# A change to a kernel

A Trainium2 kernel in raw Bass. Each change is traced through the code before it is run; then its result is given, and at the end why.

## The inputs

From the reference program:

~~~python
D_MODEL = 1024
BATCH = 1
SEQ = 512
DEPTH = 2
MLA_HEADS = 8
MLA_NOPE = 64
MLA_ROPE = 32
MLA_V = 64
MLA_Q_RANK = 256
MLA_KV_RANK = 128
ROPE_BASE = 10000.0
Q_BLOCK = 128
POS_MAX_OFFSET = 4096
MLSTM_HEADS = 4
MLSTM_DH = 64
MLSTM_CHUNK = 64
M_INIT = -1e30
SSD_HEADS = 4
SSD_HEADDIM = 64
SSD_GROUPS = 2
SSD_HPG = SSD_HEADS // SSD_GROUPS
SSD_STATE = 128
SSD_CONV = 5
SSD_CHUNK = 128
MLA_OUT = MLA_HEADS * MLA_V
MLSTM_W = MLSTM_HEADS * MLSTM_DH
SSD_INNER = SSD_HEADS * SSD_HEADDIM
MIX_WIDTH = MLA_OUT + MLSTM_W + SSD_INNER
SSD_CONV_DIM = SSD_INNER + 2 * SSD_GROUPS * SSD_STATE
IN_SIZES = (MLA_Q_RANK, MLA_KV_RANK, MLA_ROPE,
            MLSTM_W, MLSTM_W, MLSTM_W, MLSTM_W, 4 * MLSTM_HEADS,
            SSD_INNER, SSD_CONV_DIM, 2 * SSD_HEADS)
IN_WIDTH = sum(IN_SIZES)
N_GROUPS = 4
EXPERTS_PER_GROUP = 4
N_EXPERTS = N_GROUPS * EXPERTS_PER_GROUP
TOP_K = 2
D_EXPERT = 256
DEEPNORM_ALPHA = (2 * DEPTH) ** 0.25
DEEPNORM_BETA = (8 * DEPTH) ** -0.25
def setup_inputs(seed=0):
    out = dict(first_inputs(seed))
    for name, value in second_inputs(seed + 1).items():
        if name != "x":
            out[name + "_2"] = value
    return out
def setup_inputs(seed=0):
    import zlib
    import numpy as np
    out = dict(_drawn_inputs(seed))
    spreads = {}
    factors = {'mla_q_norm': 8.0,
     'mla_kv_norm': 8.0,
     'mlstm_norm': 6.533,
     'ssd_conv_b': 3.964,
     'ssd_d': 8.0,
     'ssd_norm': 4.462,
     'router_group_b': 5.733,
     'router_expert_b': 7.81}
    for name, (base, spread) in spreads.items():
        noise = np.random.default_rng([zlib.crc32(name.encode()), seed]).standard_normal(out[name].shape)
        drawn = base * np.exp(spread * noise) if base else spread * noise
        out[name] = __import__('jax').numpy.asarray(drawn.astype(out[name].dtype))
    for name, factor in factors.items():
        out[name] = (out[name] * factor).astype(out[name].dtype)
    return out
~~~

## The kernel

This version passes the check below. Parts that the changes do not touch are left out, as marked.

~~~python
from contextlib import ExitStack, contextmanager
import numpy as np
import concourse.bass as bass
from concourse import mybir
F32 = mybir.dt.float32
F32R = mybir.dt.float32r
I32 = mybir.dt.int32
ALU = mybir.AluOpType
ACT = mybir.ActivationFunctionType
AX = mybir.AxisListType.X
P = 128
S = 512
T = S // P
D = 1024
KD = D // P
DEPTH = 2
BANK = 512
# ... lines 18 to 20 left out
MLA_H, NOPE, ROPE, MLA_V = 8, 64, 32, 64
QK = NOPE + ROPE
Q_RANK, KV_RANK = 256, 128
ML_H, ML_D = 4, 64
SSD_H, SSD_P, SSD_G, SSD_N, CONV = 4, 64, 2, 128, 5
# ... lines 26 to 28 left out
KR = CKV + KV_RANK
# ... lines 30 to 32 left out
MO = MV + ML_H * ML_D
MG = MO + ML_H * ML_D
# ... lines 35 to 37 left out
SDT = XBC + NXBC
IN1 = SDT + 2 * SSD_H
CC = NXBC // P
GROUPS, PER_GROUP = 4, 4
EXPERTS = GROUPS * PER_GROUP
NR = GROUPS + EXPERTS
# ... lines 44 to 46 left out
F_CH = 256
# ... lines 48 to 52 left out
B_MQ, B_MK, B_MV, B_DQ, B_DK, B_DV, B_SQ, B_SK, B_SV, B_IQ, B_IK, B_IW, IN2 = np.cumsum(
# ... lines 54 to 63 left out
class Env:
    def __init__(self, nc):
        self.nc, self.ctx, self.sems = nc, None, {}
    def sem(self, stage, name):
        key = f"{stage}_{name}"
        if key not in self.sems:
            self.sems[key] = self.ctx.enter_context(self.nc.semaphore(key))
        return self.sems[key]
    @contextmanager
    def semaphores(self):
# ... lines 74 to 79 stand in the diff
class Link:
    def __init__(self, eng, sem):
        self.eng, self.sem, self.n = eng, sem, 0
    def __call__(self, ins):
        ins.then_inc(self.sem, 1)
        self.n += 1
        self.eng.wait_ge(self.sem, self.n)
def per_tile(ap, width):
    return ap.unsqueeze(2).to_broadcast([ap.shape[0], ap.shape[1], width])
class WeightStream:
    RAW, SPLIT, UNIT = 3, 2, 2048
    def __init__(self, env, ctx):
        self.nc, self.env, self.sources, self.sent = env.nc, env, [], 0
        self.hi_split = self.lo_split = 0
        def sem(name):
            return ctx.enter_context(env.nc.semaphore(f"stream_{name}"))
        self.loaded = [sem(f"loaded{s}") for s in range(self.RAW)]
        self.hi_ready, self.lo_ready, self.used = sem("hi_ready"), sem("lo_ready"), sem("used")
        self.kept = {}
    def add(self, packed_units, units):
        at = 0
# ... lines 101 to 109 left out
    def load(self, sp, upto):
        for u in range(self.sent, min(upto, len(self.sources))):
            if u >= self.RAW:
                sp.wait_ge(self.lo_ready, u - self.RAW + 1)
            sp.dma_start(self.views(u, self.env.raw[:, u % self.RAW]), self.sources[u]
                         ).then_inc(self.loaded[u % self.RAW], 16)
            self.sent = u + 1
    def load_early(self, sp, units, loaded):
        for u in units:
            sp.dma_start(self.views(u, self.env.raw[:, u % self.RAW]), self.sources[u]).then_inc(loaded, 16)
# ... lines 120 to 131 left out
    def split_hi(self, act, u):
# ... lines 133 to 135 left out
        act.wait_ge(self.loaded[u % self.RAW], 16 * (u // self.RAW + 1))
        if u >= self.SPLIT and u not in self.kept:
            act.wait_ge(self.used, u - self.SPLIT + 1)
        n = int(np.prod(self.sources[u].shape[1:]))
        self.nc.scalar.activation(self.split_tiles(u)[0][:, 0:n], self.env.raw[:, u % self.RAW, 0:n], ACT.Copy
                                  ).then_inc(self.hi_ready, 1)
# ... lines 142 to 146 left out
    def make_lo(self, eng, u):
        eng.wait_ge(self.hi_ready, u + 1)
# ... lines 149 to 165 left out
def transpose_stage(env, stage, jobs, ahead=None):
    nc, ps, ident = env.nc, env.ps, env.ident
    pairs = isinstance(jobs[0][1], tuple)
    turned = env.sem(stage, "turned")
    act_copied, dve_copied = env.sem(stage, "act_copied"), env.sem(stage, "dve_copied")
    with nc.Block() as block:
# ... lines 172 to 188 left out
        def _(act):
            if ahead is not None:
                env.stream.split_hi(act, ahead)
            for i in range(0, len(jobs), 1 if pairs else 2):
                src, dst, scale = bank(act, i)
# ... lines 194 to 196 left out
        def _(dve):
            for i in range(0 if pairs else 1, len(jobs), 1 if pairs else 2):
                src, dst, scale = bank(dve, i)
# ... lines 200 to 209 left out
                else:
                    ins = nc.vector.tensor_scalar(dst, src, scale, None, ALU.mult)
                ins.then_inc(dve_copied, 1)
        if ahead is not None:
            @block.sync
            def _(sp):
                env.stream.load(sp, ahead + env.stream.RAW + 1)
            @block.gpsimd
            def _(pool):
                env.stream.split_lo(pool, ahead)
def weight_units(name, K, first, last, width=BANK, rows=4 * P):
    return [(name, r, min(r + rows, K), c, min(c + width, last))
            for c in range(first, last, width) for r in range(0, K, rows)]
class Entry:
    def __init__(self, env, ctx, stage, x, xt, landing=None, rows=None, gain=None, rms=False, x_loaded=None):
# ... lines 225 to 240 stand in the diff
        return self.xt[n][:, 4 * b:4 * b + 4, t * P:(t + 1) * P]
    def wide(self, x):
        return x.rearrange("p (i c) -> p i c", i=2)
    def sync(self, sp, early):
        stream = self.env.stream
        for u in early:
            sp.sem_inc(stream.loaded[u % stream.RAW], 16)
# ... lines 248 to 258 stand in the diff
            pe.wait_ge(self.normed, t + 1)
        if self.x_loaded:
            pe.wait_ge(self.x_loaded[t], 16)
        for b in range(2):
            if t >= 2:
                pe.wait_ge(self.lo_done, 2 * (t - 2) + b + 1)
            for j in range(4):
# ... lines 266 to 295 left out
    def rms_root(self, act, t):
        nc = self.env.nc
        if self.rows:
            act.wait_ge(self.normed, t + 1)
# ... lines 300 to 304 left out
    def scalar(self, act):
# ... lines 306 to 313 left out
        for t in range(T):
            if t:
                self.hi(act, t - 1)
            act.wait_ge(self.mean_ready, t + 1)
            nc.scalar.activation(self.landing(t), self.x[:, t, :], ACT.Square, bias=self.mean[:, t:t + 1],
                                 accum_out=self.var[:, t:t + 1]).then_inc(self.squared, 1)
            act.wait_ge(self.squared, t + 1)
            nc.scalar.activation(self.rs[:, t:t + 1], self.var[:, t:t + 1], ACT.Sqrt, scale=1.0 / D, bias=self.env.eps5
                                 ).then_inc(self.rooted, 1)
# ... lines 323 to 330 left out
    def centre(self, v, t):
        x, half = self.x[:, t, :], self.half[:, t, :]
        v.wait_ge(self.rows_loaded[t], 16)
        v.scalar_tensor_tensor(out=x, in0=half, scalar=1.0, in1=self.landing(t), op0=ALU.mult, op1=ALU.add,
                               accum_out=self.sums[:, t:t + 1]).then_inc(self.summed, 1)
# ... lines 336 to 368 left out
def x_transposes(env, src, dst, scale=None):
    return [([src[:, t, k * P:(k + 1) * P] for t in range(T)], dst[:, k, :],
             None if scale is None else scale[:, k:k + 1]) for k in range(KD)]
def pair_transposes(src, pair, scale=None):
# ... lines 373 to 390 left out
        half = local.enter_context(nc.sbuf_tensor("rope_half", [P, T, ROPE // 2], F32, allow_name_mangling=True))
# ... lines 392 to 528 left out
def first_layer_units(base=0):
# ... lines 530 to 532 left out
    first_out = base + len(units)
    units += weight_units("w_out", D, 0, D)
    return units, jobs, first_uq, first_out
def first_projection_stage(env, entry, early_units, jobs, proj, vec, convw, gates, dt, cols, cqt, xc, scratch, room):
    nc, ps, ident, stream, xt = env.nc, env.ps, env.ident, env.stream, entry.xt
# ... lines 538 to 543 left out
     roots, latent_scaled, latent_turned, latent_hi, scanned, turned_back, z_gated, step) = (env.sem("proj1", n) for n in names)
# ... lines 545 to 564 left out
    with ExitStack() as local:
        def tile(name, *shape):
            return local.enter_context(nc.sbuf_tensor(f"gates_{name}", [P, *shape], F32, allow_name_mangling=True))
        early_room = room.rearrange("p (i t c) -> p i t c", i=5, t=T)
        pre, e, u, one, ln = (early_room[:, i] for i in range(5))
# ... lines 570 to 574 left out
        with nc.Block() as blk:
# ... lines 576 to 683 left out
            def _(dve):
# ... lines 685 to 729 left out
                for i, (c, w, _) in enumerate(latents):
                    for t in range(T):
                        src = proj[:, t, c:c + w]
# ... lines 733 to 765 left out
def mla_project_stage(env, first, cqt, proj, cos, sin, tables, q_nope, k_nope, q_rope, k_rope, k_wide, rotated, v, o_gate, o_gain):
# ... lines 767 to 775 left out
    with nc.Block() as block:
# ... lines 777 to 825 left out
        def _(dve):
# ... lines 827 to 831 left out
            src = proj[:, :, KR:KR + ROPE].unsqueeze(2).to_broadcast([P, T, P // ROPE, ROPE])
# ... lines 833 to 846 left out
def mla_attention_stage(env, q_nope, k_nope, q_rope, k_rope, v, yt, prefetch):
# ... lines 848 to 854 left out
    with ExitStack() as local:
        def tile(name, *shape):
            return local.enter_context(nc.sbuf_tensor(f"mla_{name}", [P, *shape], F32, allow_name_mangling=True))
# ... lines 858 to 863 left out
        with nc.Block() as block:
# ... lines 865 to 868 left out
            def _(pe):
                for i in range(N + 3):
                    if i < N:
# ... lines 872 to 875 left out
                        for h in range(2):
                            rows = slice(h * NOPE, (h + 1) * NOPE)
                            nc.tensor.matmul(score(i, h), q_nope[p][rows, q], k_nope[p][rows, :], start=True, stop=False)
                        for h in range(2):
                            m, r = divmod((2 * p + h) * ROPE, P)
                            rows = slice(r, r + ROPE)
# ... lines 882 to 1106 left out
class MixerEnd:
# ... lines 1108 to 1110 left out
    def __init__(self, env, proj, vec, h_sum, y_ssd, first_out):
        self.env, self.proj, self.vec, self.h_sum, self.y_ssd = env, proj, vec, h_sum, y_ssd
        self.first_out = first_out
        names = ("gated", "squared", "times_gain", "variances", "roots", "inverse", "scaled")
        (self.gated, self.squared, self.times_gain, self.variances, self.roots, self.inverse,
         self.scaled) = (env.sem("mixer_end", n) for n in names)
    def room(self, ctx):
        W = ML_H * ML_D
        def tile(name, *shape):
            return ctx.enter_context(self.env.nc.sbuf_tensor(f"end_{name}", [P, *shape], F32, allow_name_mangling=True))
# ... lines 1121 to 1187 left out
class Router:
    def __init__(self, env, ctx, weights, vec, rank, facts, passes, fill_rows):
        self.fill_rows = fill_rows
        self.env, self.weights, self.vec, self.rank, self.facts, self.passes = env, weights, vec, rank, facts, passes
        names = ("weights_loaded", "logits_ready", "shifted", "exp_done", "counted", "ranked", "x_saved", "vector_step")
        (self.loaded, self.logits_ready, self.shifted, self.exp_done, self.counted, self.ranked, self.x_saved,
         self.step) = (env.sem("router", n) for n in names)
        def tile(name, *shape):
            return ctx.enter_context(env.nc.sbuf_tensor(f"router_{name}", [P, *shape], F32, allow_name_mangling=True))
        self.wr = tile("w", KD, NR)
        G = T * GROUPS
        self.logits_of, self.group_logits = tile("logits", GROUPS * T, PER_GROUP), tile("group_logits", T, GROUPS)
        self.top, self.eq, self.rem, self.first, self.rest = (tile("top", G), tile("eq", G, PER_GROUP), tile("rem", G),
                                                              tile("first", G, PER_GROUP), tile("rest", G, PER_GROUP))
        self.top2, self.eq2, self.rem2, self.second = (tile("top2", G), tile("eq2", G, PER_GROUP), tile("rem2", G),
                                                       tile("second", G, PER_GROUP))
        self.both, self.lower, self.rem3 = tile("both", G, PER_GROUP), tile("lower", G, PER_GROUP), tile("rem3", G)
        self.gtop, self.geq, self.grem, self.oh = tile("gtop", T), tile("geq", T, GROUPS), tile("grem", T), tile("oh", T, GROUPS)
        self.e, self.ge, self.part, self.gp, self.scale = (tile("e", G, PER_GROUP), tile("ge", T, GROUPS), tile("part", G),
                                                           tile("gp", T), tile("scale", T, GROUPS))
        self.most, self.more, self.pair = tile("most", 1), tile("more", 1), tile("pair", EXPERTS)
        self.sums = tile("sums", T + 1, EXPERTS)
        self.sel, self.sel2, self.comb = tile("sel", T, EXPERTS), tile("sel2", T, EXPERTS), tile("comb", T, EXPERTS)
# ... lines 1211 to 1231 left out
        env, nc, ps, sel = self.env, self.env.nc, self.env.ps, self.sel
# ... lines 1233 to 1236 left out
    def choose(self, dve):
        env, ps, v = self.env, self.env.ps, self.env.nc.vector
# ... lines 1239 to 1243 left out
        sel, sel2, comb, sums, facts, most, more = self.sel, self.sel2, self.comb, self.sums, self.facts, self.most, self.more
# ... lines 1245 to 1260 left out
        src = ps[:, 6, 0:T * NR].rearrange("p (t c) -> p t c", t=T)
# ... lines 1262 to 1366 left out
def out_layernorm_stage(env, stage, first, yt, x, gains, router, xt):
# ... lines 1368 to 1373 left out
    with ExitStack() as local:
        def tile(name, *shape):
            return local.enter_context(nc.sbuf_tensor(f"{stage}_{name}", [P, *shape], F32, allow_name_mangling=True))
        out_weights(env, local, stage, first)
        gb, st, mv, rs = tile("gb", 2 * D), tile("stats", T, 2, 6), tile("mv", T, 2), tile("rs", T)
# ... lines 1379 to 1480 left out
def out_ffn_stage(env, stage, first, first_ffn, yt, xo, x, gains, small, out, saved):
# ... lines 1482 to 1488 left out
     hidden_done, hidden_hi, hidden_lo, stored, tile_summed) = (env.sem(stage, n) for n in names)
    w_loaded = [env.sem(stage, f"w_loaded{s}") for s in range(4)]
    OUT, C, RING, FC = 4, FF_CH, 4, F_CH // P
    nf = C * FC
    HALF_T = S // 2
    down = first_ffn + 2 * C
# ... lines 1495 to 1498 left out
    at = {cp: g for g, cp in enumerate(order)}
# ... lines 1500 to 1510 left out
    with ExitStack() as local:
        def tile(name, *shape, dtype=F32):
            return local.enter_context(nc.sbuf_tensor(f"{stage}_{name}", [P, *shape], dtype, allow_name_mangling=True))
# ... lines 1514 to 1613 left out
        with nc.Block() as block:
            @block.sync
            def _(sp):
                stream.load(sp, first + OUT)
                sp.dma_start(g_row, gains.to_broadcast([P, D])).then_inc(gains_loaded, 16)
                def load_unit(u):
                    src = stream.sources[first_ffn + u]
# ... lines 1621 to 1834 left out
            def _(dve):
# ... lines 1836 to 1948 left out
                for g in range(6, N + RING):
# ... lines 1950 to 1960 left out
                    if g == N:
                        wait_lo(dve, at[C - 1, "P7"])
                        wait_lo(dve, at[C - 1, "P4"])
# ... lines 1964 to 1970 left out
                    if g == N + RING - 1:
                        stream.split_lo(v, down + 1)
# ... lines 1973 to 1975 left out
                for m in range(len(downs)):
                    stream.split_lo(v, down + m + 1)
                    if m in (len(downs) // 2 - 1, len(downs) - 1):
                        half = downs[m][0]
                        for t in range(T):
                            if t < T - 1:
                                dve.wait_ge(tile_summed, half * (T - 1) + t + 1)
                            else:
                                dve.wait_ge(stream.used, down + m + 1)
# ... lines 1985 to 1991 stand in the diff
        self.nc, self.sent = nc, 0
        extra = ctx.enter_context(nc.sbuf_tensor("expert_raw", [P, 3, WeightStream.UNIT], F32, allow_name_mangling=True))
        pairs = pair_tile(nc, ctx, "expert_w", 2, WeightStream.UNIT)
        self.raw = [env.raw[:, s, :] for s in range(WeightStream.RAW)] + [extra[:, s, :] for s in range(3)]
        self.hi = [env.w_hi[:, s, :] for s in range(2)] + [pairs[0][:, s, :] for s in range(2)]
        self.lo = [env.w_lo[:, s, :] for s in range(2)] + [pairs[1][:, s, :] for s in range(2)]
        order = [("gu", 0)]
        for e in range(1, EXPERTS):
            order += [("gu", e), ("down", e - 1)]
        order += [("down", EXPERTS - 1)]
        self.sources, self.at, self.by_pool, self.count = [], {}, [], []
        for kind, e in order:
            self.at[kind, e] = len(self.sources)
            n = EXPERT_ORDER[e]
            self.sources += [gate_up[2 * n], gate_up[2 * n + 1]] if kind == "gu" else [down[n]]
            self.by_pool += [False, False] if kind == "gu" else [e < EXPERTS - 1]
        for u, pool in enumerate(self.by_pool):
            self.count.append(sum(p == pool for p in self.by_pool[:u + 1]))
        self.loaded = [env.sem("experts", f"loaded{s}") for s in range(len(self.raw))]
        self.hi_ready, self.used = env.sem("experts", "hi_ready"), env.sem("experts", "used")
        self.lo_dve, self.lo_pool = env.sem("experts", "lo_dve"), env.sem("experts", "lo_pool")
    def wait_split(self, eng, u):
        eng.wait_ge(self.lo_pool if self.by_pool[u] else self.lo_dve, self.count[u])
    def load_all(self, sp):
        n = len(self.raw)
        for u, src in enumerate(self.sources):
            if u >= n:
                self.wait_split(sp, u - n)
            a, b = src.shape[1:]
            sp.dma_start(self.raw[u % n].rearrange("p (a b) -> p a b", a=a), src).then_inc(self.loaded[u % n], 16)
    def split_hi(self, act, u):
        n = len(self.raw)
        act.wait_ge(self.loaded[u % n], 16 * (u // n + 1))
        if u >= len(self.hi):
            act.wait_ge(self.used, u - len(self.hi) + 1)
        self.nc.scalar.activation(self.hi[u % len(self.hi)], self.raw[u % n], ACT.Copy).then_inc(self.hi_ready, 1)
    def split_lo(self, eng, u):
        eng.wait_ge(self.hi_ready, u + 1)
        eng.tensor_tensor(self.lo[u % len(self.lo)], self.raw[u % len(self.raw)], self.hi[u % len(self.hi)].bitcast(F32),
                          ALU.subtract).then_inc(self.lo_pool if self.by_pool[u] else self.lo_dve, 1)
    def ready(self, pe, u):
# ... lines 2033 to 2042 stand in the diff
    lower_loaded, lower_added = env.sem("experts", "lower_loaded"), env.sem("experts", "lower_added")
    next_hi, next_lo = env.sem("experts", "next_hi"), env.sem("experts", "next_lo")
    E, FC = EXPERTS, F_CH // P
    BX, BH, BT, BO, BI = 0, 2, 4, 5, 7
    AHEAD = 4
    with ExitStack() as local:
        def tile(name, *shape, dtype=F32):
            return local.enter_context(nc.sbuf_tensor(f"expert_{name}", [P, *shape], dtype, allow_name_mangling=True))
        w = ExpertWeights(env, local, gate_up, down)
        take = tile("take", 2, T, SLOTS, dtype=F32R)
        to_token, to_row = tile("token", E, dtype=I32), tile("row", E, dtype=I32)
        weight = tile("weight", E)
        xg = tile("xg", 3, D)
# ... lines 2056 to 2058 left out
        og = tile("out", 2, D)
        def x_bank(b):
            return ps[:, BX + b, :].rearrange("p (k s) -> p k s", k=4)
        with nc.Block() as block:
            @block.sync
            def _(sp):
                w.load_all(sp)
                for s in range(2):
                    sp.wait_ge(scattered[s], 16 * len(range(s, LOWER_DONE, 2)))
                for t in range(T):
                    sp.dma_start(lower_rows[:, t, :], env.expert_rows[S + t * P:S + (t + 1) * P, :]).then_inc(lower_loaded, 16)
                for u in range(len(w.sources) - 6, len(w.sources) - 3):
                    w.wait_split(sp, u)
# ... lines 2072 to 2078 stand in the diff
                    pe.wait_ge(placed, e + 1)
                    if e:
                        pe.wait_ge(index_ready, e)
                    for t in range(T):
                        last = nc.tensor.matmul(ps[:, BI, e * 4:(e + 1) * 4], take[:, e % 2, t, :], facts[:, t, EXPERT_ORDER[e], :],
                                                start=(t == 0), stop=(t == T - 1))
                    last.then_inc(facts_ready, 1)
                def turn_x(e):
                    pe.wait_ge(gathered[e % 3], 16 * (e // 3 + 1))
# ... lines 2088 to 2094 left out
                def gate_up_product(e):
# ... lines 2096 to 2098 left out
                    for half in range(2):
# ... lines 2100 to 2104 left out
                        last.then_inc(w.used, 1)
                def turn_hidden(e):
                    pe.wait_ge(hidden_done, e + 1)
                    if e:
                        pe.wait_ge(hidden_lo, e)
# ... lines 2110 to 2112 left out
                    last.then_inc(hidden_turned, 1)
                def down_product(e):
                    pe.wait_ge(hidden_lo, e + 1)
                    w_hi, w_lo = w.ready(pe, w.at["down", e])
                    for half, stored in enumerate((stored_first, stored_second)):
# ... lines 2118 to 2123 left out
                        last.then_inc(down_done, 1)
                    pe.wait_ge(down_done, 2 * e + 2)
                    pe.sem_inc(w.used, 1)
# ... lines 2127 to 2141 left out
            def _(act):
# ... lines 2143 to 2146 left out
                def out_first(e):
                    act.wait_ge(down_done, 2 * e + 1)
                    if e >= 2:
                        act.wait_ge(scattered[e % 2], 16 * (e // 2))
                    nc.scalar.activation(og[:, e % 2, 0:BANK], ps[:, BO, :], ACT.Copy).then_inc(stored_first, 1)
# ... lines 2152 to 2179 left out
            def _(dve):
# ... lines 2181 to 2203 left out
                def add_lower(t):
                    dve.wait_ge(lower_loaded, 16 * T)
                    v.scalar_tensor_tensor(out=lower_rows[:, t, :], in0=x[:, t, :], scalar=ALPHA, in1=lower_rows[:, t, :],
                                           op0=ALU.mult, op1=ALU.add).then_inc(lower_added, 1)
# ... lines 2208 to 2216 left out
                for e in range(E):
# ... lines 2218 to 2224 left out
                    if e >= 2:
                        dve.wait_ge(hidden_turned, e - 1)
# ... lines 2227 to 2233 left out
                    dve.wait_ge(hidden_hi, e + 1)
                    v.tensor_tensor(ht_lo[:, e % 2, :, :], ps[:, BT, 0:F_CH].rearrange("p (f s) -> p f s", f=FC),
                                    ht_hi[:, e % 2, :, :].bitcast(F32), ALU.subtract).then_inc(hidden_lo, 1)
# ... lines 2237 to 2243 left out
                dve.wait_ge(next_hi, 1)
                env.stream.early_lo(v, next_units[0], next_lo)
                out_second(E - 1)
                dve.wait_ge(rows_sent, 1)
                dve.wait_ge(next_hi, 2)
# ... lines 2249 to 2253 left out
            def _(pool):
                def gather(e):
# ... lines 2256 to 2258 left out
                    nc.gpsimd.indirect_dma_start(xg[:, e % 3, :], None, env.x_rows,
                                                 bass.IndirectOffsetOnAxis(ap=to_token[:, e:e + 1], axis=0),
                                                 bounds_check=S - 1, oob_is_err=False).then_inc(gathered[e % 3], 16)
                def scatter(e):
                    pool.wait_ge(stored_first, e + 1)
                    pool.wait_ge(stored_second, e + 1)
                    nc.gpsimd.indirect_dma_start(env.expert_rows, bass.IndirectOffsetOnAxis(ap=to_row[:, e:e + 1], axis=0),
                                                 og[:, e % 2, :], None, bounds_check=2 * S - 1, oob_is_err=False
                                                 ).then_inc(scattered[e % 2], 16)
# ... lines 2268 to 2271 left out
                for e in range(E):
                    if e + 3 < E:
                        gather(e + 3)
                    if e < E - 1:
                        w.split_lo(nc.gpsimd, w.at["down", e])
                    if e:
                        scatter(e - 1)
                scatter(E - 1)
                pool.sem_inc(rows_sent, 1)
                for s in range(3):
# ... lines 2282 to 2287 stand in the diff
def chunks_of(pair, n=KD):
    return [(pair[0][:, k, :], pair[1][:, k, :]) for k in range(n)]
def early_units(first):
    return range(first, first + WeightStream.RAW)
def first_mixers(env, l, dram, base, x, x_loaded, y, vec, convw, cos, sin, outer):
    nc = env.nc
    units, jobs, first_uq, first_out = first_layer_units(base)
# ... lines 2295 to 2306 stand in the diff
            spare = shared[:, o:o + 2 * S].rearrange("p (i s) -> p i s", i=2)
            room = shared[:, o + 2 * S:o + 2 * S + 5 * T * 16]
            def scratch(i):
# ... lines 2310 to 2318 stand in the diff
            chunk = [shared[:, i * S:(i + 1) * S] for i in range(10)]
            q_nope, k_nope, q_rope = chunk[0:4], chunk[4:8], chunk[8:10]
            k_rope, k_wide, *rotated = (y[:, i, 0:S] for i in range(4))
            v, W = y[:, :, D // 2:], ML_H * ML_D
            mla_project_stage(env, first_uq, cqt, proj, cos, sin, env.turned_tables, q_nope, k_nope, q_rope, k_rope, k_wide,
                              rotated, v, proj[:, :, MO:MO + W], vec[:, V_MN:V_MN + W].unsqueeze(1).to_broadcast([P, T, W]))
            latent.close()
            yt = chunks_of(pair_tile(nc, outer, "yt_mla", KD // 2, S, side="right"), KD // 2)
            mla_attention_stage(env, q_nope, k_nope, q_rope, k_rope, v, yt, first_out + 3)
        with ExitStack() as rec:
# ... lines 2329 to 2332 left out
            decay_stage(env, decay_units(proj, cols, dt, vx, vec, h_sum, y_ssd), cols, minus_cols,
                        MixerEnd(env, proj, vec, h_sum, y_ssd, first_out))
        yt_rec = pair_tile(nc, outer, "yt_rec", KD // 2, S, side="right")
        transpose_stage(env, "y_t", pair_transposes(lambda t, k: y[:, t, D // 2 + k * P:D // 2 + (k + 1) * P], yt_rec),
                        first_out)
        yt += chunks_of(yt_rec, KD // 2)
    return yt, first_out
def first_experts(env, l, dram, x, y, vec, out, yt, first_out, small):
    nc = env.nc
    at = layer_of(dram, l)
# ... lines 2343 to 2348 stand in the diff
        with out, ExitStack() as turned:
# ... lines 2350 to 2360 stand in the diff
        ap = ap[tuple([slice(l, l + 1)] + [slice(None)] * (len(ap.shape) - 1))]
        if len(ap.shape) == 2:
            return ap
        dims = [f"d{i}" for i in range(1, len(ap.shape))]
        return ap.rearrange(f"a {' '.join(dims)} -> (a {dims[0]}) {' '.join(dims[1:])}")
    return at
def index_score(proj, t):
    return proj[:, t, B_IQ:B_IQ + (t + 1) * P]
class IndexSearch:
    TAKEN, ROUNDS, LATE = -3e38, N_TOP // 8, 8
    def __init__(self, env, ctx, proj):
        self.env, self.proj = env, proj
        self.tiles = list(range(N_TOP // P, T))
        self.top = ctx.enter_context(env.nc.sbuf_tensor("index_top", [P, T, 8], F32, allow_name_mangling=True))
        self.masks = ctx.enter_context(env.nc.sbuf_tensor("index_masks", [P, T, S], F32R, allow_name_mangling=True))
        self.masked = env.sem("index", "masked")
# ... lines 2377 to 2389 left out
def second_projection_units(base=0):
    units, jobs = [], []
    index_half = (IN2 - B_IQ) // 2
    for c, w, heads in ((B_IQ, index_half, None), (B_IQ + index_half, index_half, None), (B_MQ, BANK, (0, (0, 1))),
                        (B_DQ, BANK, (1, (0, 0))), (B_DK, BANK, (1, (1, 1))), (B_SQ, BANK, (2, (0, 1))),
                        (B_MV, 256, None), (B_SV, 256, None), (B_DV, BANK, None)):
        rows = P * min(k for k in (1, 2, 4, KD) if 2 * k * w > WeightStream.UNIT or k == KD)
# ... lines 2397 to 2399 left out
def second_layer_units(base=0):
    units, jobs = second_projection_units(base)
    first_out = base + len(units)
# ... lines 2403 to 2408 left out
def second_projection_stage(env, entry, early_units, iqk_t, relu, jobs, proj, vec2, iw, lam, subln, diff_gain, late_rounds):
    nc, ps, ident, causal, stream, ht = env.nc, env.ps, env.ident, env.causal, env.stream, entry.xt
    names = ("tile_done", "tile_stored", "squared", "roots", "inverses", "scaled", "lambda_dots", "lambda_exps", "rotated",
             "turned", "turned_copied", "logits_ready", "relu_done", "added", "vector_step")
    (tile_done, tile_stored, squared, roots, inverses, scaled, dots, exps, rotated, turned, turned_copied, logits_ready,
     relu_done, added, step) = (env.sem("proj2", n) for n in names)
# ... lines 2415 to 2417 left out
    normed = [c for c, j in enumerate(jobs) if j[4]]
# ... lines 2419 to 2422 left out
    NTURN = IDX_H // 2 + 1
# ... lines 2424 to 2426 left out
    after = (NTURN + 1) // 2
    logits_at = {slots[after + i // 3]: range(i, min(i + 3, len(logits))) for i in range(0, len(logits), 3)}
    with ExitStack() as local:
        def tile(name, *shape):
            return local.enter_context(nc.sbuf_tensor(name, [P, *shape], F32, allow_name_mangling=True))
# ... lines 2432 to 2439 left out
        with nc.Block() as block:
# ... lines 2441 to 2445 left out
            def _(pe):
                def between(n, t):
                    for i in turns_at.get((n, t), ()):
# ... lines 2449 to 2451 left out
                        for s in range(T):
                            src = ik2[:, s, :] if i == NTURN - 1 else proj[:, s, B_IQ + i * P:B_IQ + (i + 1) * P]
# ... lines 2454 to 2601 left out
class DiffEnd:
    NH, W, FIRST = 4, 128, 20
    def __init__(self, env, ctx, y):
        self.env, self.y = env, y
        tile = lambda name, *shape: ctx.enter_context(env.nc.sbuf_tensor(name, [P, *shape], F32, allow_name_mangling=True))
        self.squares, self.ss = tile("diff_squares", self.NH, self.W), tile("diff_ss", T, self.NH)
        names = ("squared", "root", "inverse")
        self.squared, self.root, self.inverse = (env.sem("diff_end", n) for n in names)
# ... lines 2610 to 2632 left out
def pair_attention_stage(env, stage, pairs, lam, search, diff_end, prefetch):
# ... lines 2634 to 2643 left out
    with ExitStack() as local:
        def tile(name, *shape):
            return local.enter_context(nc.sbuf_tensor(f"{stage}_{name}", [P, *shape], F32, allow_name_mangling=True))
# ... lines 2647 to 2759 left out
            def _(pool):
                diff_end.pool(pool)
def second_layer(env, l, dram, x, y, rows, base, vec2, gains, small, out, saved):
    nc = env.nc
    at = layer_of(dram, l)
    units, jobs, first_out, first_ffn = second_layer_units(base)
    with ExitStack() as local:
# ... lines 2767 to 2772 stand in the diff
            env.ident_r, env.causal_r = exact[:, 0, :], exact[:, 1, :]
            diff_gain = tile(mix, "diff_gain", 1)
            with ExitStack() as pre:
# ... lines 2776 to 2785 stand in the diff
            rows.close()
            with ExitStack() as heads:
                qk_t = tile(heads, "qk_t", 16, S)
                cols = ([B_MQ + c * P for c in range(4)] + [B_DQ + c * P for c in range(8)]
                        + [B_SQ + c * P for c in range(4)])
                is_q = [True, True, False, False] + [True] * 4 + [False] * 4 + [True, True, False, False]
                transpose_stage(env, "qk_t", [([proj[:, t, c:c + P] for t in range(T)], qk_t[:, n, :],
# ... lines 2793 to 2797 left out
                for name, n_pairs, q0, k0, v0, y0, w in (("diff", 4, 4, 8, B_DV, B_DQ, 2 * HD),
# ... lines 2799 to 2821 left out
def build(nc, dram, out, debug=None):
    with ExitStack() as ctx:
        env = Env(nc)
        def tile(name, *shape):
            return ctx.enter_context(nc.sbuf_tensor(name, [P, *shape], F32, allow_name_mangling=True))
        x = tile("x", T, D)
        env.raw = tile("weights_raw", WeightStream.RAW, WeightStream.UNIT)
        env.x_rows = nc.dram_tensor("x_rows", [S, D], F32, kind="Internal").ap()
        env.expert_rows = nc.dram_tensor("expert_rows", [2 * S, D], F32, kind="Internal").ap()
        env.w_hi, env.w_lo = pair_tile(nc, ctx, "weights", WeightStream.SPLIT, WeightStream.UNIT)
        env.consts = tile("consts", NK)
        eps = tile("eps", 2)
        cos1, sin1 = tile("cos1", T, ROPE // 2), tile("sin1", T, ROPE // 2)
        env.ps = ctx.enter_context(nc.psum_tensor("ps", [P, NBANK, BANK], F32))
        env.ident = env.consts[:, K_ID:K_ID + P]
        env.keep_ge = env.consts[:, K_GE:K_GE + P]
        env.ones = env.consts[:, K_ONES:K_ONES + P]
        env.slot_numbers = env.consts[:, K_SLOT:K_SLOT + SLOTS]
        env.token_numbers = env.consts[:, K_TOK:K_TOK + T]
        env.tie_order = env.consts[:, K_TIE:K_TIE + 4]
        env.keep_le = env.consts[:, K_LE:K_LE + P]
        env.causal = env.consts[:, K_CAUSAL:K_CAUSAL + P]
        env.cos2 = env.consts[:, K_COS:K_COS + T * HALF].rearrange("p (t c) -> p t c", t=T)
        env.sin2 = env.consts[:, K_SIN:K_SIN + T * HALF].rearrange("p (t c) -> p t c", t=T)
        env.eps5, env.eps6 = eps[:, 0:1], eps[:, 1:2]
        saved = ctx.enter_context(nc.semaphore("output_saved"))
        env.consts_loaded = ctx.enter_context(nc.semaphore("consts_loaded"))
        x_loaded = [ctx.enter_context(nc.semaphore(f"x_loaded{t}")) for t in range(T)]
        small_loaded = ctx.enter_context(nc.semaphore("small_loaded"))
        vec, vec2, gains2 = tile("vec1", NV1), tile("vec2", NV2), tile("gains2", 2 * KD + 1)
        convw = tile("convw", CC, CONV + 1)
        env.lam_c = tile("lam_c", 2)
        env.stream = WeightStream(env, ctx)
# ... lines 2855 to 2859 left out
        def first_small(l):
            at = layer_of(dram, l)
            return [(vec[:, :], at("vec1").to_broadcast([P, NV1])), (convw[:, :, :], at("conv1"))]
        def second_small(l):
            at = layer_of(dram, l)
            return [(vec2[:, :], at("vec2").to_broadcast([P, NV2])), (gains2[:, :], at("gains2")),
                    (env.lam_c[:, :], at("lam_init").to_broadcast([P, 2]))]
        def load(sp):
            sp.dma_start(env.consts[:, :], dram["consts"]).then_inc(env.consts_loaded, 16)
            for t in range(T):
                sp.dma_start(x[:, t, :], dram["x"][0, t * P:(t + 1) * P, :]).then_inc(x_loaded[t], 16)
                env.stream.load(sp, t)
                if t == 0:
                    for dst, src in first_small(0):
                        sp.dma_start(dst, src).then_inc(small_loaded, 16)
            sp.wait_ge(small_loaded, 32)
        first_kind = ctx.enter_context(ExitStack())
        rows = ctx.enter_context(ExitStack())
        y = rows.enter_context(nc.sbuf_tensor("y1", [P, T, D], F32, side="right", allow_name_mangling=True))
        turned = first_kind.enter_context(nc.sbuf_tensor("rope_turned", [P, 2, S], F32, allow_name_mangling=True))
        env.turned_tables = turned[:, 0, :], turned[:, 1, :]
        with env.semaphores():
# ... lines 2882 to 2887 stand in the diff
                first_experts(env, l, dram, x, y, vec, kept, yt, first_out,
                              first_small(l + 1) if l + 1 < DEPTH else second_small(0))
        with env.semaphores():
            for l in range(DEPTH):
                more = l + 1 < DEPTH
                second_layer(env, l, dram, x, y, rows, second_at[l], vec2, gains2, second_small(l + 1) if more else [],
                             None if more else out[0], saved)
                if more:
                    env.end_layer()
# ... lines 2897 to 2914 left out
def packed(i):
    n = DEPTH
    def rows(*names):
# ... lines 2918 to 2942 left out
    gate_up = np.concatenate([np.asarray(i["expert_w_gate"]), np.asarray(i["expert_w_up"])], 3)
# ... lines 2944 to 2952 left out
def kernel(**inputs):
# ... lines 2954 to 2957 left out
    dram = {k: nc.dram_tensor(f"in_{k}", list(a.shape), mybir.dt.from_np(a.dtype), kind="ExternalInput").ap()
# ... lines 2959 to 2963 left out
~~~

## The check

Each version is built for the chip and then run in the instruction-level simulator with its race detector on. The run must end, and the outputs must be finite and agree with the reference within bounds. A version can fail by a data race, a semaphore race, a deadlock, NaN or inf, wrong values, a read of memory that it has not written, or a refusal by the build. The simulator fills memory that was never written with NaN and refuses most reads of bytes that still belong to an earlier tile.

## Change 1, to the kernel above

~~~diff
--- before.py
+++ after.py
@@ -74,6 +74,11 @@
         with ExitStack() as ctx:
             self.ctx, self.sems = ctx, {}
             yield
+    @contextmanager
+    def held(self, ctx):
+        inner, self.ctx = self.ctx, ctx
+        yield
+        self.ctx = inner
     def end_layer(self):
         nums = [s.num for s in self.sems.values()]
         self.nc.all_engine_barrier(sems_to_clear=range(min(nums), max(nums) + 1))
@@ -225,16 +230,16 @@
         nc = env.nc
         self.x_loaded = x_loaded
         self.env, self.x, self.xt, self.landing, self.rows, self.gain, self.rms = env, x, xt, landing, rows, gain, rms
-        names = ("g_loaded", "b_loaded", "summed", "mean_ready", "centred", "squared", "rooted", "inverted", "normed",
+        names = ("summed", "mean_ready", "centred", "squared", "rooted", "inverted", "normed",
                  "turned", "hi_done", "lo_done", "rms_squared", "rms_rooted", "rms_ready")
-        (self.g_loaded, self.b_loaded, self.summed, self.mean_ready, self.centred, self.squared, self.rooted,
+        (self.summed, self.mean_ready, self.centred, self.squared, self.rooted,
          self.inverted, self.normed, self.turned, self.hi_done, self.lo_done, self.rms_squared, self.rms_rooted,
          self.rms_ready) = (env.sem(stage, f"entry_{n}") for n in names)
-        self.rows_loaded = [env.sem(stage, f"entry_rows_loaded{t}") for t in range(T)]
         facts = ctx.enter_context(nc.sbuf_tensor(f"{stage}_entry", [P, 6, T], F32, allow_name_mangling=True))
         self.sums, self.mean, self.var, self.rs, self.rms_of, self.unread = (facts[:, i] for i in range(6))
         if rows:
-            self.half, self.more_rows, self.gains, (self.g, self.b) = rows
+            self.half, loads, (self.g, self.b) = rows
+            self.rows_loaded, (self.g_loaded, self.b_loaded) = loads.rows_loaded, loads.norm_loaded
     def bank(self, t, b):
         return self.env.ps[:, 4 + 2 * (t % 2) + b, :].rearrange("p (k s) -> p k s", k=4)
     def part(self, n, t, b):
@@ -248,11 +253,6 @@
         if early:
             sp.sem_inc(stream.hi_ready, stream.SPLIT)
             sp.sem_inc(stream.lo_ready, stream.SPLIT)
-        for t in range(T if self.rows else 0):
-            sp.dma_start(self.landing(t), self.more_rows[t * P:(t + 1) * P, :]).then_inc(self.rows_loaded[t], 16)
-            for n in range(0 if t else 2):
-                src = self.gains[:, n * D:(n + 1) * D].rearrange("a (i c) -> a i c", i=2).to_broadcast([P, 2, BANK])
-                sp.dma_start((self.g, self.b)[n], src).then_inc((self.g_loaded, self.b_loaded)[n], 16)
     def turn(self, pe, t):
         nc, ident = self.env.nc, self.env.ident
         if self.rows:
@@ -1985,7 +1985,7 @@
                             d = x[:, t, half * BANK:(half + 1) * BANK]
                             v.tensor_tensor(d, d, out_bank(half, t), ALU.add).then_inc(stored, 1)
 EXPERT_EVENTS = ("padded", "placed", "facts_ready", "index_ready", "x_turned", "x_hi", "x_lo", "silu_done", "hidden_done",
-                 "hidden_turned", "hidden_hi", "hidden_lo", "down_done", "stored_first", "stored_second", "rows_sent")
+                 "hidden_turned", "hidden_hi", "hidden_lo", "down_done", "stored_first", "stored_second", "rows_sent", "rows_seen")
 class ExpertWeights:
     def __init__(self, env, ctx, gate_up, down):
         nc = env.nc
@@ -2033,10 +2033,33 @@
         self.wait_split(pe, u)
         a = self.sources[u].shape[1]
         return tuple(w[u % len(w)].rearrange("p (a b) -> p a b", a=a) for w in (self.hi, self.lo))
-def expert_stage(env, gate_up, down, rank, facts, next_units, small, x, lower_rows):
+def expert_semaphores(env):
+    for n in EXPERT_EVENTS:
+        env.sem("experts", n)
+    for n, count in (("gathered", 3), ("scattered", 2), ("loaded", WeightStream.RAW + 3), ("rows_loaded", T)):
+        for s in range(count):
+            env.sem("experts", f"{n}{s}")
+    for n in ("next_loaded", "small_loaded", "lower_loaded", "lower_added", "next_hi", "next_lo", "hi_ready", "used", "lo_dve",
+              "lo_pool", "gain_loaded", "offset_loaded"):
+        env.sem("experts", n)
+class EntryLoads:
+    def __init__(self, env, landing, rows, gains, norm):
+        self.landing, self.rows, self.gains, self.norm = landing, rows, gains, norm
+        self.rows_loaded = [env.sem("experts", f"rows_loaded{t}") for t in range(T)]
+        self.norm_loaded = [env.sem("experts", n) for n in ("gain_loaded", "offset_loaded")]
+    def all(self):
+        return self.rows_loaded + self.norm_loaded
+    def load_norm(self, sp):
+        for n in range(2):
+            src = self.gains[:, n * D:(n + 1) * D].rearrange("a (i c) -> a i c", i=2).to_broadcast([P, 2, BANK])
+            sp.dma_start(self.norm[n], src).then_inc(self.norm_loaded[n], 16)
+    def load_rows(self, sp):
+        for t in range(T):
+            sp.dma_start(self.landing(t), self.rows[t * P:(t + 1) * P, :]).then_inc(self.rows_loaded[t], 16)
+def expert_stage(env, gate_up, down, rank, facts, next_units, small, x, lower_rows, entry_loads):
     nc, ps, ident = env.nc, env.ps, env.ident
     (padded, placed, facts_ready, index_ready, x_turned, x_hi, x_lo, silu_done, hidden_done, hidden_turned, hidden_hi,
-     hidden_lo, down_done, stored_first, stored_second, rows_sent) = (env.sem("experts", n) for n in EXPERT_EVENTS)
+     hidden_lo, down_done, stored_first, stored_second, rows_sent, rows_seen) = (env.sem("experts", n) for n in EXPERT_EVENTS)
     gathered = [env.sem("experts", f"gathered{s}") for s in range(3)]
     scattered = [env.sem("experts", f"scattered{s}") for s in range(2)]
     next_loaded, small_loaded = env.sem("experts", "next_loaded"), env.sem("experts", "small_loaded")
@@ -2072,7 +2095,13 @@
                 env.stream.load_early(sp, next_units, next_loaded)
                 for dst, src in small:
                     sp.dma_start(dst, src).then_inc(small_loaded, 16)
+                sp.wait_ge(down_done, 2 * E)
+                entry_loads.load_norm(sp)
                 sp.wait_ge(small_loaded, 16 * len(small))
+                for s in range(2):
+                    sp.wait_ge(scattered[s], 16 * (E // 2))
+                sp.sem_inc(rows_seen, 1)
+                entry_loads.load_rows(sp)
             @block.tensor
             def _(pe):
                 def find_facts(e):
@@ -2282,6 +2311,7 @@
                     pool.wait_ge(gathered[s], 16 * len(range(s, E, 3)))
                 for s in range(2):
                     pool.wait_ge(scattered[s], 16 * (E // 2))
+                pool.wait_ge(rows_seen, 1)
                 nc.gpsimd.dma_reset(range(gathered[0].num, scattered[1].num + 1))
 def pair_tile(nc, ctx, name, *shape, side="left"):
     return tuple(ctx.enter_context(nc.sbuf_tensor(f"{name}_{n}", [P, *shape], F32R, side=side, allow_name_mangling=True)) for n in ("hi", "lo"))
@@ -2295,12 +2325,14 @@
     with ExitStack() as mix:
         def tile(ctx, name, *shape):
             return ctx.enter_context(nc.sbuf_tensor(name, [P, *shape], F32, allow_name_mangling=True))
+        assert not l or nc.sbuf_base == env.entry_at
         proj = tile(mix, "proj1", T, IN1)
         gates, dt, cols = tile(mix, "gates", T, 24), tile(mix, "dt", T, 8), tile(mix, "cols", T, 32)
         with ExitStack() as early:
             NC = (Q_RANK + KV_RANK) // P
             latent = early.enter_context(ExitStack())
             cqt = pair_tile(nc, latent, "cqt", NC, S, side="right")
+            assert not l or nc.sbuf_base == env.entry_at + 4 * T * (IN1 + 24 + 8 + 32)
             shared = tile(early, "shared", 10 * S)
             o = CC * (S + 2 * PAD)
             xc = shared[:, 0:o].rearrange("p (c s) -> p c s", c=CC)
@@ -2310,9 +2342,8 @@
                 return y[0:16, i // 2, (i % 2) * S:(i % 2 + 1) * S] if i < 2 * T else spare[0:16, i - 2 * T, :]
             with ExitStack() as local:
                 xt = pair_tile(nc, local, "xt", KD, S)
-                gb = proj[:, :, MG - BANK:MG]
-                entry = Entry(env, local, "proj1", x, xt, lambda t: shared[:, t * D:(t + 1) * D],
-                              (y, env.expert_rows[0:S, :], layer_of(dram, l - 1)("ln2"), (gb[:, 0:2], gb[:, 2:4])) if l else None,
+                landing, norm = first_entry_place(proj, shared)
+                entry = Entry(env, local, "proj1", x, xt, landing, (y, env.entry_loads, norm) if l else None,
                               x_loaded=None if l else x_loaded)
                 first_projection_stage(env, entry, early_units(base) if l else [], jobs, proj, vec, convw, gates,
                                        dt[:, :, :], cols, cqt, xc, scratch, room)
@@ -2343,6 +2374,7 @@
     with ExitStack() as local:
         def tile(name, *shape):
             return local.enter_context(nc.sbuf_tensor(name, [P, *shape], F32, allow_name_mangling=True))
+        start = nc.sbuf_base
         rank = tile("expert_rank", T, EXPERTS)
         facts = local.enter_context(nc.sbuf_tensor("slot_facts", [P, T, EXPERTS, 4], F32R, allow_name_mangling=True))
         passes = local.enter_context(nc.sbuf_tensor("passes", [P, 1], I32, allow_name_mangling=True))
@@ -2350,11 +2382,32 @@
             xt = turned.enter_context(nc.sbuf_tensor("router_xt", [P, KD, S], F32, allow_name_mangling=True))
             router = Router(env, turned, at("router"), vec, rank, facts, passes, l == 0)
             out_layernorm_stage(env, "out1", first_out, yt, x, at("ln1"), router, xt)
-        env.end_layer()
+        if l + 1 < DEPTH:
+            env.entry_at = start
+            next_proj = nc.alloc_sbuf_tensor_at("proj1_early", [P, T, IN1], F32, offset=start)
+            rows_early = nc.alloc_sbuf_tensor_at("shared_early", [P, T * D], F32, offset=start + 4 * T * (IN1 + 24 + 8 + 32))
+            landing, norm = first_entry_place(next_proj, rows_early)
+        else:
+            env.entry_at = start - 4 * 2 * S
+            next_proj = nc.alloc_sbuf_tensor_at("proj2_early", [P, T, IN2], F32, offset=env.entry_at)
+            landing, norm = second_entry_place(next_proj)
+        env.entry_loads = EntryLoads(env, landing, env.expert_rows[0:S, :], at("ln2"), norm)
         n = nc.values_load(passes[0:1, 0:1], min_val=1, max_val=-(-S // SLOTS))
+        for loaded in env.entry_loads.all():
+            nc.sync.sem_inc(loaded, 16)
         with nc.Fori(0, n):
-            expert_stage(env, at("expert_gu"), at("expert_down"), rank, facts, early_units(first_out + 4), small, x, y)
+            for loaded in env.entry_loads.all():
+                nc.sync.wait_ge(loaded, 16)
             env.end_layer()
+            expert_stage(env, at("expert_gu"), at("expert_down"), rank, facts, early_units(first_out + 4), small, x, y,
+                         env.entry_loads)
+def first_entry_place(proj, shared):
+    gb = proj[:, :, MG - BANK:MG]
+    return lambda t: shared[:, t * D:(t + 1) * D], (gb[:, 0:2], gb[:, 2:4])
+def second_entry_place(proj):
+    c = B_DK + P
+    gb = proj[:, :, c + D:c + D + BANK]
+    return lambda t: proj[:, t, c:c + D], (gb[:, 0:2], gb[:, 2:4])
 def layer_of(dram, l):
     def at(name):
         ap = dram[name]
@@ -2767,6 +2820,7 @@
         def tile(ctx, name, *shape):
             return ctx.enter_context(nc.sbuf_tensor(name, [P, *shape], F32, allow_name_mangling=True))
         with ExitStack() as mix:
+            assert l or -(-nc.sbuf_base // 32) * 32 == env.entry_at
             proj = tile(mix, "proj2", T, IN2)
             iw, lam = tile(mix, "iw", T, IDX_H), tile(mix, "lam", 1)
             exact = mix.enter_context(nc.sbuf_tensor("exact", [P, 2, P], F32R, allow_name_mangling=True))
@@ -2776,10 +2830,8 @@
                 ht = pair_tile(nc, pre, "attn_ht", KD, S)
                 room = tile(pre, "index_room", IDX_H // 2 + 3, S) if l else y.rearrange("p t (i s) -> p (t i) s", i=2)
                 chunk = [room[:, i, :] for i in range(IDX_H // 2 + 3)]
-                gb = proj[:, :, B_DV:B_DV + BANK]
-                entry = Entry(env, pre, "proj2", x, ht, lambda t: proj[:, t, B_DQ:B_DQ + D],
-                              None if l else (y, env.expert_rows[0:S, :], layer_of(dram, DEPTH - 1)("ln2"),
-                                              (gb[:, 0:2], gb[:, 2:4])), gains[:, 0:KD], True)
+                landing, norm = second_entry_place(proj)
+                entry = Entry(env, pre, "proj2", x, ht, landing, None if l else (y, env.entry_loads, norm), gains[:, 0:KD], True)
                 second_projection_stage(env, entry, [] if l else early_units(base), chunk[0:IDX_H // 2 + 1], chunk[IDX_H // 2 + 1:],
                                         jobs, proj, vec2, iw, lam[:, 0:1], gains[:, 2 * KD:2 * KD + 1],
                                         diff_gain[:, 0:1], IndexSearch.LATE)
@@ -2882,6 +2934,8 @@
             rope_table_stage(env, dram["positions"], cos1[:, :, :], sin1[:, :, :], env.turned_tables, eps, load)
             env.end_layer()
         with env.semaphores(), first_kind:
+            with env.held(ctx):
+                expert_semaphores(env)
             for l in range(DEPTH):
                 kept = ExitStack()
                 yt, first_out = first_mixers(env, l, dram, first_at[l], x, x_loaded, y, vec, convw, cos1[:, :, :], sin1[:, :, :], kept)
~~~

### Trace

1. Hunks.
 - `held` makes `env.sem` enter the outer `ctx` for a while.
 - `Entry` drops its own `g_loaded`, `b_loaded` and `rows_loaded`, and takes them from `loads`. Its sync loop of row and gain DMAs goes.
 - `EXPERT_EVENTS` gains `rows_seen`. `expert_semaphores` creates every expert semaphore. `EntryLoads` issues the moved DMAs.
 - The expert sync queue gains a `down_done` wait, `load_norm`, `scattered` waits, `rows_seen` and `load_rows`. The pool queue waits on `rows_seen` before `dma_reset`.
 - `first_mixers` gets two asserts and `first_entry_place`.
 - `first_experts` places early tensors at `start` or `start - 4096`. The `end_layer` before the loop goes, and the one in the loop moves ahead of `expert_stage`.
 - The second layer's landing moves from `B_DQ` to `B_DK + P`, its gains from `B_DV` to `c + D`.
 - `build` creates the held semaphores.

2. Do the early bytes for the next first-kind layer equal the later tiles? From the reference sizes, MG = 256+128+32+4*256 = 1440 and IN1 = 2488. `proj1` takes 4*4*2488 = 39808 B, `gates` 384, `dt` 128, `cols` 512, in all 40832, which is `4*T*(IN1+24+8+32)`. Each is a multiple of 32. `cqt` is on the right side. The asserts compare both bases, and `shared` is the next left tile, so the addresses agree.

3. What lives under those bytes in the expert stage? From `start`: `rank` 256 B, `facts` 1024 B, `passes` padded to 32, so the stage begins at 1312. `expert_raw` is 1312..25888, the hi pair 25888..42272, the lo pair 42272..58656. Gains columns 928..1440 give 3712..5760 and 13664..15712 (g), 23616..25664 and 33568..35616 (b). Rows are 40832..57216. All lie in weight buffers. `rank` and `facts`, which a second pass reads again, are untouched.

4. Are the weight buffers dead at `sp.wait_ge(down_done, 2 * E)`? Each expert increments twice: 2 after e=0, 16 after e=7, 32 after e=15. PE passes `self.wait_split(pe, u)` before using a unit, and each lo split waited on `hi_ready`, so reads of raw by ACT, DVE and Pool precede the last product. TensorE matmuls complete in program order, as the Trainium skill's TensorE page says, so the increment to 32 covers earlier reads too. The loads into raw landed before their splits. No unordered access remains there.

5. Second-kind placement. `entry_at = start - 4096` is the base of `rope_turned` ([2, 512] fp32), free after `first_kind`. That tile began on a 32-byte boundary, so rounding up the later base gives it again, as the assert demands. The order of projection columns suggests DK = 1280, DV = 1792, SQ = 2304, IQ = 3072; the index widths are in omitted lines, but `index_score` needs 512 and 64+8 more seem likely, giving IN2 = 3656. Then c = 1408.
 Relative to `entry_at`, rows are 5632..9728, 20256..24352, 34880..38976 and 49504..53600. Gains are 9728..11776, 24352..26400, 38976..41024 and 53600..55648. Here the weights cover 5408..62752, so the first row starts 224 B past `facts` and the last gain ends inside. The old column 768 would have begun at 3072, over the rope tables, and run across `rank` and `facts`; the new column avoids that.

6. Does a projection job overwrite the moved landing or gains too soon? Jobs run IQ, IQ, MQ, DQ, DK, SQ, MV, SV, DV. Landing columns 1408..2432 are first written by DK, the fifth job; before, DQ, the fourth. Gains 2432..2944 are first written by SQ, the sixth; before, DV, the last. Gains for tile 3 are read before its `normed`, which PE awaits in `turn` before the first job's tile 3. If each job runs over all four tiles, as the unit stream implies, SQ comes afterwards. The loop itself is left out. Index columns from 3072 are clear of 2944.

7. DRAM order. `load_rows` reads `expert_rows[0:S]`. Scatters per slot are 8, giving 128 = `16 * (E // 2)`; sync waits for both slots. The full multiple of 16 means landed data, given the slot waits `16 * (e // 2)` before reuse. With n = 2, the next pass starts with sync waiting 16 on all six load semaphores, followed by the barrier, so neither new weights nor new scatters meet the old loads.

8. Semaphore values. Layer 0: sync adds 16 to six zeros, waits 16, `end_layer` clears, and the stage brings each to 16. A middle pass repeats this. The last pass leaves 16 for `Entry`. In layer 1 the pre-loop increment makes 32; its wait is met, then cleared to 0, and the stage again leaves 16. Readers of the old 16 were in earlier Blocks. Could a second DMA be in flight on one of them? No: each gets a single DMA per pass.

9. Clears lost with the old trailing `end_layer`. The last clear comes before the last `expert_stage`. All names seen in that stage (`loaded0..5`, `hi_ready`, `used`, `lo_dve`, `lo_pool`, `lower_*`, `next_*`, `small_loaded`) are in `expert_semaphores`, hence held. The rest are zero when the first context frees them. `range(gathered[0].num, scattered[1].num + 1)` stays five consecutive names in creation order. The held ones come first in their context. The count grows by about 44 in the second context; the total cannot be formed from printed lines.

10. Deadlock? Sync waits for 32 on `down_done`, but the early and small loads are issued before it, so ACT and DVE have what `next_hi` needs. Pool's scatters need only `stored_first` and `stored_second`. Pool waits `rows_seen` after its own scatter waits, and sync increments it after the same values. This also keeps `dma_reset` behind sync's wait. No cycle.

11. Removed barrier before `values_load`. `passes` is written within the router's Block, whose end orders that write before `values_load`. The clear formerly here is now the first thing in the loop, before any expert semaphore is used.

12. Are the bytes written under `proj1_early` readable as `proj1`? Addresses match, and the writes come after the expert tiles' last use. Whether the builder accepts `alloc_sbuf_tensor_at` over live tiles is not shown; the Trainium skill does not say. The gain source is `ln2` of the layer just finished, the same layer as the removed `l - 1` and `DEPTH - 1`.

13. Weighing: no certain fault found. The riskiest new access is the gain DMA into dead weight slots, closed by `sp.wait_ge(down_done, 2 * E)`; for rows it is the `scattered` waits, and for the next pass the in-loop waits before `end_layer`. Remaining doubt lies in the overlapping allocation and the omitted job loop. The forecast is a pass.

Verdict before the run: it passes the check (chance of passing: 77 in 100).

### Result

The version read memory that it had not written, or went out of bounds.

~~~text
RuntimeError: Attempt to read data for sbuf tensor shared_6236 (id: 121) accessed memory that's potentially conflicting with
  - shared_early_4036 (line 2388, 
~~~

## Trying a fix

The message, cut after `(line 2388, `, names a read of `shared_6236` whose bytes still belong to `shared_early_4036`, the tensor that `rows_early` allocates. `load_rows` writes the four row tiles through that handle. In layer 1 `first_mixers` builds `landing` afresh with `first_entry_place(proj, shared)`, so `centre` reads `self.landing(t)` through `shared`, which has not written them. Equal addresses, which the asserts confirm, do not transfer ownership. The new `first_entry_place(proj, shared)` line set this off. The gains written through `proj1_early` have the same slip, and so have rows and gains of `proj2_early` in the first `second_layer`. A repair must read each loaded byte through the handle that wrote it. `EntryLoads` already keeps both views, so choosing them at the two `Entry` calls leaves the early DMAs in place.

~~~diff
--- before.py
+++ after.py
@@ -2343,5 +2343,5 @@
             with ExitStack() as local:
                 xt = pair_tile(nc, local, "xt", KD, S)
-                landing, norm = first_entry_place(proj, shared)
+                landing, norm = (env.entry_loads.landing, env.entry_loads.norm) if l else first_entry_place(proj, shared)
                 entry = Entry(env, local, "proj1", x, xt, landing, (y, env.entry_loads, norm) if l else None,
                               x_loaded=None if l else x_loaded)
@@ -2831,5 +2831,5 @@
                 room = tile(pre, "index_room", IDX_H // 2 + 3, S) if l else y.rearrange("p t (i s) -> p (t i) s", i=2)
                 chunk = [room[:, i, :] for i in range(IDX_H // 2 + 3)]
-                landing, norm = second_entry_place(proj)
+                landing, norm = second_entry_place(proj) if l else (env.entry_loads.landing, env.entry_loads.norm)
                 entry = Entry(env, pre, "proj2", x, ht, landing, None if l else (y, env.entry_loads, norm), gains[:, 0:KD], True)
                 second_projection_stage(env, entry, [] if l else early_units(base), chunk[0:IDX_H // 2 + 1], chunk[IDX_H // 2 + 1:],
~~~

Rows and gains are now written and read through one handle at each entry that loads early, and addresses, sizes and semaphores stay unchanged. The later `xc` and projection results are written through `shared` and `proj` before being read there; the entries without early rows need the same coverage. The new risk is a left-out read that touches landing bytes not rewritten, or a conflict rule that ignores later writes. A hidden semaphore or ordering fault may also appear. A pass is more likely than not. Chance of passing: 77 in 100.

The patched version passed the check.

The run confirms that reads through the writing views satisfy the check; it was not run on a chip. The patch only quiets the check: addresses and order stay the same, and the early loads remain. "The new `first_entry_place(proj, shared)` line set this off" is false: the removed call already read `shared[:, t * D:(t + 1) * D]`, and writing through `rows_early` is new. Neither hunk was tested alone. The reads of the gains stand in left-out lines, so that the gains had the same slip is inferred, not shown by the message.

## Why change 1 failed

The rule stands in the check: most reads of bytes that still belong to an earlier tile are refused. Before the change `Entry.sync` issued the row DMAs into `self.landing(t)` and `centre` read that same view, so writer and reader were one tensor.

On a chip an operand is only a start address and steps, as the SBUF page of the Trainium skill says, and the semaphores order the DMA before the read, so from the printed code only the checker objects.

The trace in hindsight. Step 12 asked exactly the right question, "Are the bytes written under `proj1_early` readable as `proj1`?", and closed it with "Addresses match". It assumed that equal addresses suffice, although the check was printed before the run. The step then turned to whether the builder accepts `alloc_sbuf_tensor_at`, which was the lesser doubt: the build went through.

Step 13 ranked the gain DMA into dead weight slots as the riskiest access; the reads of the early bytes under other names were. The patched version leaves that DMA and its wait as they were, and it passed.

Recounted, step 2 holds: 39808 + 384 + 128 + 512 = 40832. Step 3's columns start at 3712 and 13664 and its rows end at 57216, all right. Step 5 rests on inferred column constants; its row and gain ranges follow from them. The failing run stopped before that layer, and the patched version ran through it; the layer's assert on `entry_at` is a check of the build and held there. Step 5's "224 B past `facts`" is wrong: on its own numbers `facts` ends at 5376, so the first row at 5632 starts 256 B past it, and 224 B is the distance past the padded `passes`. Step 11's claim that the clear is "now the first thing in the loop, before any expert semaphore is used" is also wrong: `nc.sync.sem_inc(loaded, 16)` before the loop and `nc.sync.wait_ge(loaded, 16)` ahead of `env.end_layer()` use six of them first, as step 8 itself says. That did not cause the failure.

To carry over. When a DMA is moved ahead of the allocation of its destination and writes through an alias tensor at a fixed offset, check that every later read of the loaded bytes uses that same tensor; equal addresses do not satisfy a checker that tracks which tile owns the bytes.
